# A change to a kernel

A Trainium2 kernel in raw Bass. Each change is traced through the code before it is run; then its result is given, and at the end why.

## The inputs

From the reference program:

~~~python
D_MODEL = 1024
BATCH = 1
SEQ = 512
DEPTH = 1
D_MIX = D_MODEL
ATTN_WIDTH = D_MIX // 2
SSM_WIDTH = D_MIX - ATTN_WIDTH
QK_NOPE_DIM = 128
QK_ROPE_DIM = 64
V_HEAD_DIM = 128
N_ATTN_HEADS = ATTN_WIDTH // V_HEAD_DIM
Q_RANK = D_MODEL // 4
KV_RANK = D_MODEL // 8
ROPE_THETA = 10000.0
Q_BLOCK = 128
SSM_GROUP_CH = 16
SSM_GROUPS = SSM_WIDTH // SSM_GROUP_CH
SSM_STATE = 64
DT_MIN = 1e-3
DT_MAX = 1e-1
EPS = 1e-6
SPLITS = (Q_RANK, KV_RANK, QK_ROPE_DIM, ATTN_WIDTH, SSM_WIDTH, SSM_WIDTH)
D_IN = sum(SPLITS)
DEPTH_2 = 2
HEAD_DIM = 64
N_NSA_HEADS = 8
N_NSA_KV = 2
NSA_GROUP = N_NSA_HEADS // N_NSA_KV
N_FOX_HEADS = 8
MIX_WIDTH = (N_NSA_HEADS + N_FOX_HEADS) * HEAD_DIM
N_BRANCH = 3
CMP_LEN = 32
CMP_STRIDE = 16
CMP_HIDDEN = 256
SEL_BLOCK = 64
SEL_TOPK = 16
WINDOW = 512
SEL_Q_BLOCK = 32
ROPE_THETA_2 = 500000.0
ROPE_DIMS = HEAD_DIM // 4
D_FF = 4 * D_MODEL
NORM_EPS = 1e-6
NEG_INF = -1e30
FORCED_SCORE = 1e4
NSA_Q_COLS = N_NSA_HEADS * HEAD_DIM
def setup_inputs(seed=0):
    out = dict(first_inputs(seed))
    for name, value in second_inputs(seed + 1).items():
        if name != "x":
            out[name + "_2"] = value
    return out
def setup_inputs(seed=0):
    import zlib
    import numpy as np
    out = dict(_drawn_inputs(seed))
    spreads = {}
    factors = {'s5_lam_re': 200.0,
     'b_glu': 8.0,
     'b_nsa_gate_2': 36.326,
     'cmp_pos_k_2': 8.0,
     'cmp_b1_k_2': 64.0,
     'cmp_b2_k_2': 200.0,
     'cmp_b1_v_2': 8.0,
     'cmp_b2_v_2': 6.528,
     's5_lam_im': 24.896,
     's5_log_dt': 26.168,
     's5_b_re': 34.376,
     's5_b_im': 34.432,
     's5_c_re': 34.008,
     's5_c_im': 34.472}
    for name, (base, spread) in spreads.items():
        noise = np.random.default_rng([zlib.crc32(name.encode()), seed]).standard_normal(out[name].shape)
        drawn = base * np.exp(spread * noise) if base else spread * noise
        out[name] = __import__('jax').numpy.asarray(drawn.astype(out[name].dtype))
    for name, factor in factors.items():
        out[name] = (out[name] * factor).astype(out[name].dtype)
    return out
~~~

## The kernel

This version passes the check below. Parts that the changes do not touch are left out, as marked.

~~~python
from contextlib import ExitStack
from collections import namedtuple
import numpy as np
import concourse.bass as bass
from concourse import mybir
F32 = mybir.dt.float32
F32R = mybir.dt.float32r
I32 = mybir.dt.int32
ALU = mybir.AluOpType
ACT = mybir.ActivationFunctionType
AX_X = mybir.AxisListType.X
P = 128
SEQ = 512
D = 1024
T = SEQ // P
KD = D // P
EPS = 1e-6
Q_RANK, KV_RANK, ROPE1 = 256, 128, 64
H1, NOPE, VD = 4, 128, 128
WIDE = 512
G, CH, ST = 32, 16, 64
L = 8
NC = SEQ // L
NQ, GQ = 4, 8
# ... lines 25 to 68 left out
    half = HD // 4 // 2
# ... lines 70 to 76 left out
def swap_matrix(block, half, sign=1.0):
# ... lines 78 to 111 left out
ONE_SEMS = (
    "par_in par_ps par dt_e par_exp "
    "u_ps u_sb uT_ps uT gs_ps gs za_ps za_sq za_rstd zn znT_ps znT ga_ps ga "
    "bglu_in angle trig rope_done "
    "bc_in cT_ps cT b_bar m1 m1T_ps w1T m3 tap_ps tap_sb taps toep st_ps turn_sb tables turned state y_ps yp "
    "ge geT_ps geT glu_ps glu_x glu_s glu_y mixer_sq mixer_rstd ssm_o "
    "latent_ps score_hi rq score_lo v1 "
    "a_s_ps a_min a_exp a_pT_ps a_pT a_o_ps a_o at_o "
    "m1ix_ps mix1_act m1ix wo_lo").split()
# ... lines 121 to 127 left out
DQ = 2 * GQ
NK = L + 1
def one_units(a, unit, colblock, quad, t_blocks, sem):
# ... lines 131 to 133 left out
    quad("gs", [((0, 512), t_blocks(w, (c_gs, c_gs + 512)))], sem.gs_ps, T)
    quad("za", [((0, 448), t_blocks(w, (c_q, 448)))], sem.za_ps, T)
    quad("ga", [((0, 512), t_blocks(w, (c_ga, c_ga + 512)))], sem.ga_ps, T)
# ... lines 137 to 144 left out
    for half in range(2):
        quad(f"wo{half}", [((0, 512), t_blocks(a["w_out"][0], (512 * half, 512 * half + 512)))], sem.out_ps, 6 + 2 * half)
def build(nc, a, out, first=True, second=True):
# ... lines 148 to 160 left out
    with ExitStack() as ctx:
        sem = namedtuple("Semaphores", names)(*[ctx.enter_context(nc.semaphore("s_" + n)) for n in names])
# ... lines 163 to 172 left out
        WR = sb("WR", NS, 1024)
# ... lines 174 to 182 left out
        neghalf = sb("neghalf", T)
# ... lines 184 to 247 left out
        R_PRE1, R_QN, R_KVN, R_AO, R_SO = 0, 8, 10, 11, 15
# ... lines 249 to 459 left out
        def norm_rstd(pool, v, t):
# ... lines 461 to 463 left out
            pool_link(nc.gpsimd.tensor_scalar(ms[:, t:t + 1], ss[:, t:t + 1], 1.0 / D, EPS, ALU.mult, ALU.add))
            nc.gpsimd.tensor_tensor(rstd[:, t:t + 1], ms[:, t:t + 1], neghalf[:, 0:1], ALU.pow).then_inc(sem.rstd, 1)
# ... lines 466 to 483 left out
        def norm_evacuate_one(engine, queue, t, half):
            i = 2 * t + half
            queue.wait_ge(sem.xT, i + 1)
            for k in range(4):
                src = ps[norm_bank(0, t, half)][:, P * k:P * k + P].rearrange("p (c i) -> p i c", i=L)
                dst = HT[:, 4 * half + k, :].rearrange("p (i c) -> p i c", i=L)[:, :, t * (P // L):(t + 1) * (P // L)]
# ... lines 490 to 537 left out
        def post_factor(pool, w, t):
            pool.wait_ge(sem.post_sq, 8 * w + order_of(w).index((t, 1)) + 1)
            if w:
                pool.wait_ge(sem.x_new, T * (w - 1) + t + 1)
            pool_link(nc.gpsimd.tensor_tensor(pms[:, t:t + 1], pss[:, t, 0:1], pss[:, t, 1:2], ALU.add))
            pool_link(nc.gpsimd.tensor_scalar(pms[:, t:t + 1], pms[:, t:t + 1], 1.0 / D, EPS, ALU.mult, ALU.add))
            nc.gpsimd.tensor_tensor(prstd[:, t:t + 1], pms[:, t:t + 1], neghalf[:, 0:1], ALU.pow)\
# ... lines 545 to 552 left out
        def post_add(dve, w, t):
            dve.wait_ge(sem.post_rstd, T * w + t + 1)
            dve.wait_ge(sem.post_y, 8 * w + order_of(w).index((t, 1)) + 1)
# ... lines 556 to 622 left out
        def dve_link(ins, eng=nc.vector):
            chains["dve"] += 1
            ins.then_inc(sem.dve_chain, 1)
            eng.wait_ge(sem.dve_chain, chains["dve"])
        def pool_link(ins, eng=nc.gpsimd):
            chains["pool"] += 1
            ins.then_inc(sem.pool_chain, 1)
            eng.wait_ge(sem.pool_chain, chains["pool"])
# ... lines 631 to 634 left out
        if first:
            GA, GS = carve(0, T, WIDE), carve(2048, T, WIDE)
            ZT = carve(4096, 4, SEQ)
            YP = carve(6144, T, WIDE)
# ... lines 639 to 643 left out
            M1 = carve(15616, DQ, L * CH)
# ... lines 645 to 647 left out
            CC, SS_ = carve(19840, DQ, NC), carve(20864, DQ, NC)
# ... lines 649 to 665 left out
            TN = nc.alloc_sbuf_tensor_at("TN", [P, DQ * NC], F32, offset=at_ff)[:].rearrange("p (g c) -> p g c", g=DQ)
            DEC = [BIG[:, 8192:8704], nc.alloc_sbuf_tensor_at("DEC1", [P, GQ * NC], F32, offset=at_ff + 4 * 1024)[:]]
            C8, S8 = (v.rearrange("p (g n) -> p g n", n=L) for v in (cos2, sin2))
# ... lines 669 to 674 left out
            QR, V1 = carve(12288, 2, SEQ), carve(13312, T, WIDE)
            COS1, SIN1 = BIG[:, 15360:15872], BIG[:, 15872:16384]
            O1 = carve(16384, T, WIDE)
            PR1, PT1 = carve(18432, 2, SEQ), carve(19456, 2, SEQ)
            YG, GT_ = carve(20480, T, WIDE), carve(22528, 4, SEQ)
            GTMP, BGLU = carve(24576, 2, WIDE), BIG[:, 25600:26112]
# ... lines 681 to 692 left out
            ass, ams, ars = sb("ass", 2, T), sb("ams", T), sb("ars", 2, T)
# ... lines 694 to 718 left out
        def one_pe(pe):
# ... lines 720 to 733 left out
            def gs(m, k_from=0, k_to=KD):
                if k_from == 0:
                    pe.wait_ge(*((sem.dt_e, 2), (sem.hT, 8), (sem.uT, 4), (sem.uT, 4))[m])
                natural("gs", BANK_GS[m], m, 512, sem.gs_ps, k_from, k_to)
            def za(m, k_from=0, k_to=KD):
                if k_from == 0:
                    pe.wait_ge(sem.gs, m + 1)
                natural("za", BANK_ZA[m], m, 448, sem.za_ps, k_from, k_to)
            def zT(m):
                pe.wait_ge(sem.zn, m + 1)
                for k in range(4):
                    last = nc.tensor.transpose(ps[BANK_ZA[m]][:, P * k:P * k + P], ZN[:, m % 2, P * k:P * k + P], ident[:])
                last.then_inc(sem.znT_ps, 1)
            def ga(m, k_from=0, k_to=KD):
                if k_from == 0:
                    pe.wait_ge(*((sem.znT, 1), (sem.znT, 2), (sem.znT, 3), (sem.ga, 1))[m])
                natural("ga", BANK_GA[m], m, 512, sem.ga_ps, k_from, k_to)
            for m in range(T):
                natural("u", m, m, 512, sem.u_ps)
            s5_pe_c(pe, 0)
            turn_rows(pe)
            pe.wait_ge(sem.u_sb, T)
            for b in range(4):
                for g in range(8):
                    last = nc.tensor.transpose(ps[b][:, NC * g:NC * g + NC], U8[:, 8 * b + g, :], ident[0:NC, 0:NC])
                last.then_inc(sem.uT_ps, 1)
            gs(0, 0, 2)
            pe.wait_ge(sem.uT, 4)
            s5_pe_front(pe, 0, 0)
            gs(0, 2, 4)
# ... lines 764 to 813 stand in the diff
            attention_pe(pe)
            mix_pe(pe)
        def s5_pe_c(pe, q):
            pe.wait_ge(sem.bc_in, N_BC * (q + 1))
            if q:
                pe.wait_ge(sem.tap_sb, q)
            for j in range(4):
                last = nc.tensor.transpose(ps[4][:, P * j:P * j + P], CN[:, j, :], ident[:])
            last.then_inc(sem.cT_ps, 1)
        def s5_pe_front(pe, q, d):
            pe.wait_ge(sem.m1, 2 * q + d + 1)
            if q:
                pe.wait_ge(sem.turned, 4 * q)
            for b in (2 * d, 2 * d + 1):
# ... lines 828 to 840 left out
        def s5_pe_taps(pe, q):
            pe.wait_ge(sem.m3, 2 * q + 2)
            pe.wait_ge(sem.cT, q + 1)
            pe.wait_ge(sem.b_bar, q + 1)
            for b in range(2):
                for part in range(3):
                    for j in range(4):
                        g = 4 * b + j
                        rows = slice(32 * j, 32 * j + CH)
                        lo, hi = ps[4][rows, 240 * b:240 * b + P], ps[4][rows, 240 * b + P:240 * b + 240]
                        if part == 0:
                            last = nc.tensor.matmul(lo, BB[:, GQ + g, :], M3[:, GQ + g, CH:NK * CH], start=True, stop=True)
                        elif part == 1:
                            last = nc.tensor.matmul(lo[:, P - CH:P], BB[:, g, :], M3[:, g, 0:CH], start=False, stop=True,
                                                    skip_group_check=True)
                        else:
                            last = nc.tensor.matmul(hi, BB[:, g, :], M3[:, g, CH:L * CH], start=True, stop=True)
            last.then_inc(sem.tap_ps, 1)
        def s5_pe_outputs(pe, q):
            pe.wait_ge(sem.toep, 128 * (q + 1))
            pe.wait_ge(sem.turned, 4 * (q + 1))
            if q:
                pe.wait_ge(sem.yp, q)
            for j in range(GQ // 2):
                for part in range(3):
                    for i in range(2):
# ... lines 867 to 873 left out
                        else:
                            last = nc.tensor.matmul(y, SV[:, GQ + g, 1:NC + 1], M3[:, GQ + g, 0:L * CH], start=False, stop=True,
# ... lines 876 to 894 left out
        def latent_pe(pe):
            wq = arrived(pe, "uq")
            pe.wait_ge(sem.turned, 4 * NQ)
            pe.wait_ge(sem.znT, T)
            for h in range(H1):
                if h == 2:
                    pe.wait_ge(sem.ga, 3)
# ... lines 902 to 911 left out
                last.then_inc(sem.latent_ps, 1)
            wk = arrived(pe, "ukv")
            for h in range(H1):
                pe.wait_ge(sem.score_lo, h + 1)
                nc.tensor.matmul(ps[h][:], wk[:, 256 * h:256 * h + P], ZT[:, 2, :], start=True, stop=True).then_inc(sem.latent_ps, 1)
            for r in range(3):
                if r == 0:
                    pe.wait_ge(sem.ga, T)
                else:
                    pe.wait_ge(sem.rq, r)
                nc.tensor.matmul(ps[ROPE_BANK[r]][:], swap1[:], KRT if r == 0 else QR[:, r - 1, :], start=True, stop=True)\
                    .then_inc(sem.latent_ps, 1)
            wvv = wk.rearrange("p (h c) -> p h c", h=H1)[:, :, NOPE:NOPE + VD]
            for m in range(T):
# ... lines 926 to 932 stand in the diff
            pe.wait_ge(sem.v1, T)
            pe.wait_ge(sem.score_lo, 2 * H1 + 1 + H1)
            for u in range(NU1 + 4):
                if u < NU1:
                    h, m = u // T, u % T
                    if u >= 3:
                        pe.wait_ge(sem.a_exp, u - 2)
                    tok = slice(P * m, P * m + P)
                    product(ps[u % 3][:], [QN_R[:, h, tok], QN_LO[:, h, tok]], [KN_R[:, h, :], KN_LO[h]], True, False)
                    o = 64 * (h % 2)
                    nc.tensor.matmul(ps[u % 3][:], QS[:, h, tok], KR_HL[:, 0, :], start=False, stop=False)
                    nc.tensor.matmul(ps[u % 3][:], QS[o:o + 64, h, tok], KR_HL[o:o + 64, 1, :], start=False, stop=True)\
                        .then_inc(sem.a_s_ps, 1)
# ... lines 946 to 955 left out
                if u in SSM_TURN:
                    m = SSM_TURN.index(u)
                    pe.wait_ge(sem.ssm_o, m + 1)
                    if m:
                        pe.wait_ge(sem.m1ix, m)
                    for k in range(4):
                        last = nc.tensor.transpose(ps[7][:, P * k:P * k + P], YG[:, m, P * k:P * k + P], ident[:])
                    last.then_inc(sem.m1ix_ps, 1)
                w = u - 3
                if 0 <= w < NU1:
                    h, m = w // T, w % T
                    pe.wait_ge(sem.a_pT, w + 1)
                    if m == 0 and h >= 2:
                        pe.wait_ge(sem.a_o, h - 1)
                    for b in range(T):
                        last = nc.tensor.matmul(ps[5 + h % 2][:, P * m:P * m + P], PT1[:, w % 2, P * b:P * b + P],
                                                V1[:, b, P * h:P * h + P], start=(b == 0), stop=(b == T - 1))
                    last.then_inc(sem.a_o_ps, 1)
        WO_HI_COUNT, MIX1_HI_COUNT = (1, 2, 3, 4, 9, 10, 11, 12), (5, 6, 7, 8, 13, 14, 15, 16)
        def wo_parts(i):
            half, pair = WO_ORDER[i]
            u = by_name[f"wo{half}"]
            return WO_HI[i][:], WR_R[:, u.slot + pair, :], WR[:, u.slot + pair, :], u
        def wo_hi(act, i):
            hi, lo, whole, u = wo_parts(i)
            act.wait_ge(wring[u.slot], u.landed)
            nc.scalar.activation(hi, whole, ACT.Copy).then_inc(sem.mix1_act, 1)
        def wo_lo(pool, i):
            hi, lo, whole, u = wo_parts(i)
            pool.wait_ge(sem.mix1_act, WO_HI_COUNT[i])
            nc.gpsimd.tensor_tensor(lo, whole, hi.bitcast(F32), ALU.subtract).then_inc(sem.wo_lo, 1)
        def mix1_parts(v, m, k0):
            return v[:, k0:k0 + 4, :].rearrange("p k (c i) -> p k i c", i=L)[:, :, 2 * m:2 * m + 2, :]
        def mix1_hi(act, i, bank, row, k0):
            act.wait_ge(sem.m1ix_ps, i + 1)
            dst = mix1_parts(HT_R, i % T, k0)
            for k in range(4):
                last = nc.scalar.activation(dst[:, k, :, :], ps[bank][:, P * k:P * k + P].rearrange("p (i c) -> p i c", i=2), ACT.Copy,
                                            scale=cols[:, row + k:row + k + 1])
            last.then_inc(sem.mix1_act, 1)
        def mix_pe(pe):
            def half_product(e, k0):
                t, half = MIX_ORDER[e]
                for k in range(k0, k0 + 4):
                    i = WO_ORDER.index((half, k // 2))
                    pe.wait_ge(sem.wo_lo, i + 1)
# ... lines 1002 to 1009 left out
            for m in range(T):
                pe.wait_ge(sem.at_o, m + 1)
# ... lines 1012 to 1025 left out
        TT2 = nc.vector.tensor_tensor
# ... lines 1027 to 1055 left out
        def one_params(dve):
# ... lines 1057 to 1081 left out
            while n < L:
# ... lines 1083 to 1094 left out
        def one_phases(dve):
            _, UC, US, EA = one_params_names()
            nc.vector.tensor_copy(DECAY, EA[:, L, :])
            step = lambda s: [(W_LOW, W_HIGH)[s // 3][:, 256 * (s % 3) + P * i:256 * (s % 3) + P * i + P] for i in range(2)]
            c, w = step(0)
            nc.vector.tensor_copy(c.rearrange("p (a g) -> p a g", a=2), UC[:, L, None, :].to_broadcast([P, 2, DG]))
            nc.vector.tensor_copy(w[:, 0:DG], US[:, L, :])
            dve_link(TS(w[:, DG:], US[:, L, :], -1.0, None, ALU.mult))
# ... lines 1103 to 1109 left out
            both = cs2[:].rearrange("p (a n) -> p a n", n=L)
# ... lines 1111 to 1147 left out
        def s5_weights(dve, q):
            if q:
                dve.wait_ge(sem.m1T_ps, 4 * q)
            for d in range(2):
                s5_inputs(q, d).then_inc(sem.m1, 1)
                dve.wait_ge(sem.m1, 2 * q + d + 1)
        def s5_inputs(q, d):
            step = slice(L - 1, None, -1) if d == 0 else slice(0, L)
# ... lines 1156 to 1158 left out
            ar, ai = (by_group(v, q, d)[:, :, step][:, :, :, None].to_broadcast([P, GQ, L, CH]) for v in (AR, AI))
            bb, bw = (v[:, b_, None, :].to_broadcast([P, GQ, L, CH]) for v in (BB, BW))
# ... lines 1161 to 1164 left out
        def s5_taps_basis(dve, q):
            dve.wait_ge(sem.uT_ps, 4)
            if q:
                dve.wait_ge(sem.y_ps, q)
            dve.wait_ge(sem.cT, q + 1)
            for d in range(2):
                s5_powers(q, d).then_inc(sem.m3, 1)
                dve.wait_ge(sem.m3, 2 * q + d + 1)
# ... lines 1173 to 1180 left out
            TT2(m, ar, c1, ALU.mult)
            dve_link(TT2(t, ai, c2, ALU.mult))
            return TT2(M3[:, b_, :].rearrange("p g n -> p (g n)"), M3[:, b_, :].rearrange("p g n -> p (g n)"),
                       TMP[:, 0:GQ * NK * CH], ALU.add)
        def s5_scans(dve, q):
            flat = lambda v: v.rearrange("p g c -> p (g c)")
            both = lambda d: slice(GQ * d, GQ * d + GQ)
            dve.wait_ge(sem.tables, 2 * q + 2)
            dve.wait_ge(sem.turn_sb, 4 * q + 2)
            TT2(flat(SA), flat(CC), psum[:, 0:2, :].rearrange("p a n -> p (a n)"), ALU.mult)
            dve_link(TT2(flat(TN), flat(TN), flat(SS_), ALU.mult))
            TT2(flat(TN), flat(SA), flat(TN), ALU.add).then_inc(sem.turned, 2)
            dve.wait_ge(sem.turned, 4 * q + 2)
            for d in range(2):
# ... lines 1195 to 1213 stand in the diff
            for t in range(T):
                norm_evacuate_one(nc.vector, dve, t, 0)
                if t + 2 < T:
                    norm_scale(dve, 0, t + 2)
            one_rates(dve)
            one_params(dve)
            one_phases(dve)
            s5_b_bar(dve, 0)
            s5_weights(dve, 0)
# ... lines 1223 to 1231 stand in the diff
                    s5_b_bar(dve, q + 1)
# ... lines 1233 to 1240 stand in the diff
            dve_link(TS(ang, ANG[:, 1, :], col[:, 0:1], None, ALU.mult))
            reduce_angle(ang, ROT[:, 0, :], ROT[:, 1, :]).then_inc(sem.angle, 1)
            for h in range(H1):
                dve.wait_ge(sem.score_hi, h + 1)
                nc.vector.scalar_tensor_tensor(QN_LO[:, h, :], ps[h][:], -SCALE1, QN_R[:, h, :].bitcast(F32), ALU.mult, ALU.subtract)\
                    .then_inc(sem.score_lo, 1)
            dve.wait_ge(sem.trig, NK + 4)
            TS(SIN1, SIN1, col[:, 1:2], None, ALU.mult).then_inc(sem.angle, 1)
            dve.wait_ge(sem.angle, 2)
            for h in range(H1):
                dve.wait_ge(sem.score_hi, H1 + h + 1)
                TT2(KN_LO[h], ps[h][:], KN_R[:, h, :].bitcast(F32), ALU.subtract).then_inc(sem.score_lo, 1)
            def rope_lo(r):
                if r == 0:
# ... lines 1255 to 1285 left out
            for u in range(NU1 + 4):
                if u < NU1:
                    dve.wait_ge(sem.a_s_ps, u + 1)
                    if u >= 4:
                        dve.wait_ge(sem.a_exp, u - 3)
                    nc.vector.tensor_reduce(mn[:, u % 4:u % 4 + 1], ps[u % 3][:], AX_X, ALU.min).then_inc(sem.a_min, 1)
                z = u - 2
                if 0 <= z < NU1:
                    dve.wait_ge(sem.a_pT_ps, z + 1)
                    if z >= 2:
                        dve.wait_ge(sem.a_o_ps, z - 1)
                    nc.vector.tensor_copy(PT1[:, z % 2, :], ps[3 + z % 2][:]).then_inc(sem.a_pT, 1)
                if 4 <= u < 4 + T:
                    m = u - 4
# ... lines 1300 to 1307 stand in the diff
                    dve.wait_ge(sem.a_exp, z + 1)
                    r = rg[:, h % 3, 0:4]
                    dve_link(nc.vector.reciprocal(r, rs[:, 4 * h:4 * h + 4]))
                    dve.wait_ge(sem.a_o_ps, z + 1)
                    for m in range(T):
                        last = TS(O1[:, m, P * h:P * h + P], ps[5 + h % 2][:, P * m:P * m + P], r[:, m:m + 1], None, ALU.mult)
# ... lines 1314 to 1320 stand in the diff
                mix1_copy(dve, 4 + m, AT_BANK[m], R_AO, 0)
            mix_to_norm_dve(dve, 0, HL_IN, lambda i: split_lo(dve, 0, i))
        def mix1_copy(dve, i, bank, row, k0):
            dve.wait_ge(sem.at_o if k0 == 0 else sem.ssm_o, T)
            dve.wait_ge(sem.mix1_act, MIX1_HI_COUNT[i])
            hi, lo = mix1_parts(HT_R, i % T, k0), mix1_parts(MIX1_LO, i % T, k0)
            for k in range(4):
                last = nc.vector.scalar_tensor_tensor(lo[:, k, :, :], ps[bank][:, P * k:P * k + P].rearrange("p (i c) -> p i c", i=2),
                                                      cols[:, row + k:row + k + 1], hi[:, k, :, :].bitcast(F32), ALU.mult, ALU.subtract)
            last.then_inc(sem.m1ix, 1)
        def glu_gate(dve, m):
            dve.wait_ge(sem.glu_s, m + 1)
            TT2(YG[:, m, :], YG[:, m, :], GTMP[:, m % 2, :], ALU.mult).then_inc(sem.glu_y, 1)
        def one_act(act, post_gain):
# ... lines 1335 to 1348 left out
            def decays(q):
                act.wait_ge(sem.par, 2)
                if q:
                    act.wait_ge(sem.state, 2 * q)
# ... lines 1353 to 1357 left out
            def phases_head(q):
                act.wait_ge(sem.par, 2)
                if q:
                    act.wait_ge(sem.turned, 4 * q)
                mine = lambda v: four(v)[:, :, GQ * q:GQ * q + GQ, :]
                nc.scalar.activation(four(CC)[:, :, :, 0:8], mine(C8), ACT.Copy)
                nc.scalar.activation(four(SS_)[:, :, :, 0:8], mine(S8), ACT.Copy).then_inc(sem.tables, 1)
            for m in range(T):
                if m == 3:
                    phases_head(0)
# ... lines 1368 to 1373 left out
            def turned_c(q):
                act.wait_ge(sem.cT_ps, q + 1)
                if q:
                    act.wait_ge(sem.m3, 2 * q)
                nc.scalar.activation(C1_.rearrange("p a n -> p (a n)"), ps[4][:, 0:256], ACT.Copy, scale=col[:, 3:4])
                nc.scalar.activation(C2_.rearrange("p a n -> p (a n)"), ps[4][:, 256:512], ACT.Copy, scale=-1.0).then_inc(sem.cT, 1)
# ... lines 1380 to 1387 left out
            def states_turned(q):
                for d in range(2):
                    act.wait_ge(sem.st_ps, 2 * q + d + 1)
                    if q:
                        act.wait_ge(sem.turned, 4 * q)
                    src = ps[d][:].rearrange("p (g c) -> p g c", g=GQ)
                    nc.scalar.activation(TN[0:ST, GQ * d:GQ * d + GQ, :], src[ST:P], ACT.Copy)
                    nc.scalar.activation(TN[ST:P, GQ * d:GQ * d + GQ, :], src[0:ST], ACT.Copy, scale=-1.0).then_inc(sem.turn_sb, 1)
            def sums_turned(q, d):
                act.wait_ge(sem.state, 2 * q + d + 1)
                src = SA[:, GQ * d:GQ * d + GQ, :]
                nc.scalar.activation(TN[0:ST, GQ * d:GQ * d + GQ, :], src[ST:P], ACT.Copy)
                nc.scalar.activation(TN[ST:P, GQ * d:GQ * d + GQ, :], src[0:ST], ACT.Copy, scale=-1.0).then_inc(sem.turn_sb, 1)
            def taps_out(q):
                act.wait_ge(sem.tap_ps, q + 1)
                for j in range(4):
# ... lines 1404 to 1422 stand in the diff
                    for half in range(2):
                        src = ps[5][NC * half:NC * half + NC, :].rearrange("p (j m i n) -> p i m j n", j=4, m=T, i=2)
                        c = CH * GQ * q
                        dst = YP[NC * i:NC * i + NC, :, c:c + CH * GQ].rearrange("p m (j h n) -> p h m j n", j=4, h=2)
                        last = nc.scalar.activation(dst[:, half, :, :, :], src[:, i, :, :, :], ACT.Copy)
                last.then_inc(sem.yp, 1)
            def gs(m):
                act.wait_ge(sem.gs_ps, m + 1)
                nc.scalar.activation(GS[:, m, :], ps[BANK_GS[m]][:], ACT.Silu).then_inc(sem.gs, 1)
            def ga(m):
                act.wait_ge(sem.ga_ps, m + 1)
                nc.scalar.activation(GA[:, m, :], ps[BANK_GA[m]][:], ACT.Silu).then_inc(sem.ga, 1)
            def za(m):
                act.wait_ge(sem.za_ps, m + 1)
                src, z = ps[BANK_ZA[m]], ZN[:, m % 2, :]
                if m:
                    act.wait_ge(sem.za_rstd, m)
                act_link(nc.scalar.activation(JUNK_Z[:, 0:256], src[:, 0:256], ACT.Square, accum_out=zss[:, 0:1]))
                nc.scalar.activation(JUNK_Z[:, 0:128], src[:, 256:384], ACT.Square, accum_out=zss[:, 1:2]).then_inc(sem.za_sq, 1)
                act.wait_ge(sem.za_sq, m + 1)
                if m >= 2:
                    act.wait_ge(sem.znT_ps, m - 1)
                nc.scalar.activation(z[:, 384:448], src[:, 384:448], ACT.Copy)
                nc.scalar.activation(z[:, 448:512], src[:, 384:448], ACT.Copy)
                act.wait_ge(sem.za_rstd, m + 1)
                nc.scalar.activation(z[:, 0:256], src[:, 0:256], ACT.Copy, scale=zrs[:, m, 0:1])
                nc.scalar.activation(z[:, 256:384], src[:, 256:384], ACT.Copy, scale=zrs[:, m, 1:2]).then_inc(sem.zn, 1)
            def zT(m):
                act.wait_ge(sem.znT_ps, m + 1)
                src = ps[BANK_ZA[m]]
                for k in range(4):
                    last = nc.scalar.activation(ZT[:, k, P * m:P * m + P], src[:, P * k:P * k + P], ACT.Copy,
                                                scale=cols[:, R_QN + k:R_QN + k + 1] if k < 3 else 1.0)
                last.then_inc(sem.znT, 1)
            turned_c(0)
            for b in range(4):
                act.wait_ge(sem.uT_ps, b + 1)
                nc.scalar.activation(UT[:, 8 * b:8 * b + 8, :], ps[b][:].rearrange("p (g c) -> p g c", g=8), ACT.Copy).then_inc(sem.uT, 1)
# ... lines 1461 to 1509 stand in the diff
            nc.scalar.activation(SIN1, ROT[:, 0, :], ACT.Sin).then_inc(sem.trig, 1)
            nc.scalar.activation(COS1, ROT[:, 1, :], ACT.Sin).then_inc(sem.trig, 1)
            act.wait_ge(sem.yp, NQ)
            nc.scalar.activation(YG, YP, ACT.Gelu_apprx_tanh).then_inc(sem.ge, 1)
            for h in range(H1):
                act.wait_ge(sem.latent_ps, h + 1)
                nc.scalar.activation(QN_R[:, h, :], ps[h][:], ACT.Copy, scale=-SCALE1).then_inc(sem.score_hi, 1)
            for r in range(2):
                act.wait_ge(sem.latent_ps, H1 + r + 1)
                nc.scalar.activation(QR[:, r, :], ps[4 + r][:], ACT.Copy, scale=-SCALE1).then_inc(sem.rq, 1)
            for h in range(H1):
                act.wait_ge(sem.latent_ps, H1 + 2 + h + 1)
                nc.scalar.activation(KN_R[:, h, :], ps[h][:], ACT.Copy).then_inc(sem.score_hi, 1)
# ... lines 1523 to 1536 left out
            for m in range(T):
                act.wait_ge(sem.glu_x, m + 1)
                nc.scalar.activation(GTMP[:, m % 2, :], GTMP[:, m % 2, :], ACT.Sigmoid).then_inc(sem.glu_s, 1)
            for u in range(NU1):
                act.wait_ge(sem.a_min, u + 1)
                if u >= 2:
                    act.wait_ge(sem.a_pT_ps, u - 1)
                nc.scalar.activation(PR1[:, u % 2, :], ps[u % 3][:], ACT.Exp, bias=mn[:, u % 4:u % 4 + 1], scale=-1.0,
                                     accum_out=rs[:, u:u + 1]).then_inc(sem.a_exp, 1)
                if 1 <= u <= T:
                    m = u - 1
                    act.wait_ge(sem.glu_y, m + 1)
                    if m:
                        act.wait_ge(sem.mixer_sq, m)
# ... lines 1551 to 1558 stand in the diff
            for m in range(T):
                act.wait_ge(sem.a_o, H1 + m)
                act.wait_ge(sem.mixer_sq, T + m)
                nc.scalar.activation(JUNK1, O1[:, m, :], ACT.Square, accum_out=ass[:, 1, m:m + 1]).then_inc(sem.mixer_sq, 1)
            wo_hi(act, 6)
            wo_hi(act, 7)
# ... lines 1565 to 1570 stand in the diff
            def za(m):
                pool.wait_ge(sem.za_sq, m + 1)
                pool_link(nc.gpsimd.tensor_scalar(zms[:, 0:1], zss[:, 0:1], 1.0 / Q_RANK, EPS, ALU.mult, ALU.add))
                pool_link(nc.gpsimd.tensor_scalar(zms[:, 1:2], zss[:, 1:2], 1.0 / KV_RANK, EPS, ALU.mult, ALU.add))
                nc.gpsimd.tensor_tensor(zrs[:, m, :], zms, neghalf[:, 0:2], ALU.pow).then_inc(sem.za_rstd, 1)
            def taps(q):
                pool.wait_ge(sem.dt_e, 2)
                pool.wait_ge(sem.tap_sb, q + 1)
                pool_link(nc.gpsimd.tensor_tensor(DK, ident[0:CH, None, 0:CH].to_broadcast([CH, GQ, CH]),
                                                  DT_[:, GQ * q:GQ * q + GQ, None].to_broadcast([CH, GQ, CH]), ALU.mult))
                nc.gpsimd.tensor_tensor(KT[:, :, P - CH:P], KT[:, :, P - CH:P], DK, ALU.add).then_inc(sem.taps, 1)
            taps(0)
            taps(1)
# ... lines 1584 to 1600 stand in the diff
        PAIRS = [(kind, j) for j in range(NH // 2) for kind in ("sel", "win")] + [("fox", j) for j in range(NH // 2)]
        def group_of(u):
            pair = u // 4
            return pair // 2 if pair < NH else pair - NH // 2
        def last_unit(group):
            return 8 * group + 7 if group < NH // 2 else 4 * (group + NH // 2) + 3
        def q_of(kind, h, t):
            tok = slice(P * t, P * t + P)
            if kind == "fox":
                return fq[0:HD + 2, h, tok]
            o = HD * (h % 2)
            return qrT[o:o + HD, h // 2, tok]
        def k_of(kind, h, n):
            if kind == "fox":
# ... lines 1615 to 1922 left out
        def two_act(act, l, post_gain):
# ... lines 1924 to 2010 left out
            for u in range(NU2 + 4):
# ... lines 2012 to 2030 left out
                if u == NU2 + 3:
                    post_gain(w0, a["g_post_mix_2"][l:l + 1, :])
                if u in MIX_HI:
                    mix_hi(MIX_HI.index(u))
                if u in OUT_SPLITS:
                    split_hi(act, l, J_OUT + OUT_SPLITS.index(u))
# ... lines 2037 to 2105 left out
            post_gain(w0 + 1, a["g_post_mlp_2"][l:l + 1, :])
# ... lines 2107 to 2134 left out
        def two_dve(dve, l):
# ... lines 2136 to 2258 left out
            for u in range(NU2 + 6):
# ... lines 2260 to 2270 left out
                if u - 1 in OUT_SPLITS:
                    split_lo(dve, l, J_OUT + OUT_SPLITS.index(u - 1))
# ... lines 2273 to 2371 left out
        def two_pool(pool, l):
# ... lines 2373 to 2410 left out
            for u in range(NU2):
                scale_unit(u)
                if u in MIX_LO:
                    mix_lo(MIX_LO.index(u))
# ... lines 2415 to 2417 left out
            for p in range(NPAIR):
                if p:
                    part = lambda i: U_ALL[p % 3][:, 256 * i:256 * i + 256]
                    pool.wait_ge(sem.u_act, N_ACT * l + 5 * p + 3)
                    pool_link(nc.gpsimd.tensor_tensor(part(S1), A21_[:, p % 2, :], part(A22), ALU.add))
                    pool_link(nc.gpsimd.tensor_tensor(part(S2), part(S1), part(A11), ALU.subtract))
# ... lines 2424 to 2432 left out
            for f in range(F_PLAIN, NF):
                pool.wait_ge(sem.u_act, N_ACT * l + relu_number(f))
                r, i = relu[f % 2], f - F_PLAIN
                pool_link(nc.gpsimd.tensor_tensor(r, r, r, ALU.mult))
                pool.wait_ge(sem.prod, step_done(l, 19 if i < 3 else NSTEP - 1))
                pool_link(nc.gpsimd.tensor_copy(uT_hi[:, i, :], r))
# ... lines 2439 to 2465 left out
        if first:
            vectors1 += [(R_PRE1, a["pre_norm_g"][0]), (R_QN, a["q_norm_g"][0]), (R_KVN, a["kv_norm_g"][0]),
                        (R_AO, a["attn_out_g"][0]), (R_SO, a["ssm_out_g"][0])]
# ... lines 2469 to 2518 left out
        def _(sp):
# ... lines 2520 to 2523 left out
            for u in units:
                if u.name == "za":
# ... lines 2526 to 2529 left out
                if u.name == "ga":
# ... lines 2531 to 2533 left out
                if u.name == "glu":
                    sp.wait_ge(sem.small_in, N_EARLY)
                    sp.wait_ge(sem.turned, 4 * NQ)
# ... lines 2537 to 2561 left out
        def _(pool):
            nc.gpsimd.memset(neghalf[:], -0.5).then_inc(sem.const_set, 1)
# ... lines 2564 to 2577 left out
        def _(act):
            act.dma_start(ident[:], a["c_ident"]).then_inc(sem.consts_in, 16)
            def post_gain(w, src):
                if w:
                    act.wait_ge(sem.post_y, 8 * w)
                act.dma_start(postg[:], src.to_broadcast([P, D])).then_inc(sem.postgain_in, 16)
            if first:
                load_rows(act, rows1, vectors1)
                one_act(act, post_gain)
            if second:
                act.wait_ge(sem.cols_ready, B1 + 1)
                act.wait_ge(sem.small_in, N_SMALL)
                for l in range(DEPTH):
                    two_act(act, l, post_gain)
# ... lines 2592 to 2625 left out
_INS = ["x", "positions", "pre_norm_g", "w_in", "q_norm_g", "w_uq", "kv_norm_g", "w_ukv", "attn_out_g",
        "s5_lam_re", "s5_lam_im", "s5_log_dt", "s5_b_re", "s5_b_im", "s5_c_re", "s5_c_im", "s5_d",
        "w_glu", "b_glu", "ssm_out_g", "w_out", "post_norm_g",
# ... lines 2629 to 2648 left out
~~~

## The check

Each version is built for the chip and then run in the instruction-level simulator with its race detector on. The run must end, and the outputs must be finite and agree with the reference within bounds. A version can fail by a data race, a semaphore race, a deadlock, NaN or inf, wrong values, a read of memory that it has not written, or a refusal by the build. The simulator fills memory that was never written with NaN and refuses most reads of bytes that still belong to an earlier tile. The race detector takes semaphore waits and drains, with what follows from them, as order. Queue order serves between TensorE's matmuls and transposes, except in the row-tile case below; on another engine it does not order a compute instruction's write after an earlier compute instruction's read, whatever the distance. It also counts as data races, when nothing orders them, two engines on one PSUM bank and 32-partition quadrant, reads included; two matmuls from different row tiles of one tiling mode into one bank and quadrant; and two Pool instructions in which different Q7 cores both read or both write the same 16 partitions, the cores being counted from each operand's start partition. A wait on an engine's compute instruction covers its earlier compute instructions. Most reads of SBUF or PSUM bytes last written under another tensor's name are refused, padding included.

## Change 1, to the kernel above

~~~diff
--- before.py
+++ after.py
@@ -764,50 +764,50 @@
             s5_pe_front(pe, 0, 1)
             gs(0, 4, 6)
             s5_pe_states(pe, 0)
+            s5_pe_taps(pe, 0)
             gs(0, 6, 8)
-            gs(1, 0, 2)
-            s5_pe_taps(pe, 0)
-            gs(1, 2, 8)
+            gs(1)
             gs(2)
+            gs(3, 0, 3)
             s5_pe_outputs(pe, 0)
+            s5_pe_c(pe, 1)
             s5_pe_front(pe, 1, 0)
-            s5_pe_c(pe, 1)
-            gs(3, 0, 2)
+            gs(3, 3, 6)
             s5_pe_front(pe, 1, 1)
-            gs(3, 2, 4)
+            gs(3, 6, 8)
             s5_pe_states(pe, 1)
-            gs(3, 4, 8)
             za(0, 0, 3)
             s5_pe_taps(pe, 1)
             za(0, 3, 8)
             za(1)
-            za(2, 0, 3)
+            zT(0)
+            za(2)
+            za(3, 0, 2)
             s5_pe_outputs(pe, 1)
-            zT(0)
+            zT(1)
+            s5_pe_c(pe, 2)
             s5_pe_front(pe, 2, 0)
-            s5_pe_c(pe, 2)
-            za(2, 3, 5)
+            za(3, 2, 5)
             s5_pe_front(pe, 2, 1)
-            za(2, 5, 8)
+            za(3, 5, 8)
             s5_pe_states(pe, 2)
-            za(3, 0, 4)
-            zT(1)
-            za(3, 4, 8)
+            zT(2)
+            ga(0, 0, 2)
             s5_pe_taps(pe, 2)
-            ga(0)
-            zT(2)
-            ga(1, 0, 5)
+            ga(0, 2, 8)
+            zT(3)
+            ga(1)
+            ga(2, 0, 4)
             s5_pe_outputs(pe, 2)
+            s5_pe_c(pe, 3)
             s5_pe_front(pe, 3, 0)
-            s5_pe_c(pe, 3)
-            zT(3)
-            ga(1, 5, 8)
+            ga(2, 4, 6)
             s5_pe_front(pe, 3, 1)
-            ga(2, 0, 2)
+            ga(2, 6, 8)
             s5_pe_states(pe, 3)
-            ga(2, 2, 8)
+            ga(3, 0, 2)
             s5_pe_taps(pe, 3)
-            ga(3)
+            ga(3, 2, 8)
             s5_pe_outputs(pe, 3)
             latent_pe(pe)
             glu_pe(pe)
@@ -926,7 +926,7 @@
                 pe.wait_ge(sem.score_lo, H1 + m + 1)
                 nc.tensor.matmul(ps[m][:], ZT[:, 2, P * m:P * m + P], wvv, start=True, stop=True).then_inc(sem.latent_ps, 1)
         NU1 = H1 * T
-        SSM_TURN, SSM_COPY = (9, 11, 13, 15), (10, 12, 14, 16)
+        SSM_TURN, SSM_HI, SSM_LO = (6, 9, 12, 15), (7, 10, 13), (8, 11, 14, 17)
         AT_BANK = (2, 3, 7, 6)
         def attention_pe(pe):
             pe.wait_ge(sem.geT, T)
@@ -1195,19 +1195,19 @@
                 nc.vector.tensor_tensor_scan(flat(SA[:, both(d), :]), DEC[d], flat(TN[:, both(d), :]), 0.0, ALU.mult, ALU.add)\
                     .then_inc(sem.state, 1)
         def s5_main(dve, q):
-            flat = lambda v, d: v[:, GQ * d:GQ * d + GQ, :].rearrange("p g c -> p (g c)")
             of = lambda v, d: v[:, GQ * d:GQ * d + GQ, :]
             states = lambda d: SV[:, GQ * d:GQ * d + GQ, 1 - d:NC + 1 - d]
             rotated = lambda d: states(d)[:, :, ::-1] if d else states(d)
             if q:
                 dve.wait_ge(sem.y_ps, q)
+            dve.wait_ge(sem.state, 2 * q + 2)
             for d in range(2):
-                dve.wait_ge(sem.state, 2 * q + d + 1)
-                dve.wait_ge(sem.turn_sb, 4 * q + d + 3)
                 TT2(rotated(d), of(CC, d), of(SA, d), ALU.mult)
-                dve_link(TT2(flat(TN, d), flat(TN, d), flat(SS_, d), ALU.mult))
+            dve.wait_ge(sem.turn_sb, 4 * q + 4)
+            dve_link(TT2(TN.rearrange("p g c -> p (g c)"), TN.rearrange("p g c -> p (g c)"), SS_.rearrange("p g c -> p (g c)"), ALU.mult))
+            for d in range(2):
                 TT2(rotated(d), rotated(d), of(TN, d), ALU.subtract).then_inc(sem.turned, 1)
-                dve.wait_ge(sem.turned, 4 * q + d + 3)
+            dve.wait_ge(sem.turned, 4 * q + 4)
         def one_dve(dve):
             norm_scale(dve, 0, 0)
             norm_scale(dve, 0, 1)
@@ -1223,9 +1223,9 @@
             dve.wait_ge(sem.xT, 2 * T)
             nc.vector.memset(SV[:, 0:GQ, 0:1], 0.0)
             nc.vector.memset(SV[:, GQ:DQ, NC:NC + 1], 0.0)
+            s5_taps_basis(dve, 0)
             s5_phases(dve, 0)
             copy_cols(dve)
-            s5_taps_basis(dve, 0)
             for q in range(NQ):
                 s5_scans(dve, q)
                 if q + 1 < NQ:
@@ -1233,8 +1233,8 @@
                 s5_main(dve, q)
                 if q + 1 < NQ:
                     s5_weights(dve, q + 1)
+                    s5_taps_basis(dve, q + 1)
                     s5_phases(dve, q + 1)
-                    s5_taps_basis(dve, q + 1)
             dve.wait_ge(sem.small_in, N_EARLY)
             ang = ANG[:, 0, :]
             dve_link(nc.vector.tensor_copy(ANG[:, 1, :].rearrange("p (i c) -> p i c", i=L), POS.rearrange("p (c i) -> p i c", i=L)))
@@ -1300,8 +1300,8 @@
                     dve.wait_ge(sem.mixer_rstd, m + 1)
                     nc.vector.scalar_tensor_tensor(YG[:, m, :], YG[:, m, :], ars[:, 0, m:m + 1], GS[:, m, :], ALU.mult, ALU.mult)\
                         .then_inc(sem.ssm_o, 1)
-                if u in SSM_COPY:
-                    mix1_copy(dve, SSM_COPY.index(u), 7, R_SO, 4)
+                if u in SSM_LO:
+                    mix1_copy(dve, SSM_LO.index(u), 7, R_SO, 4)
                 z = u - 4
                 if z >= 0 and z % 4 == 3:
                     h = z // 4
@@ -1314,7 +1314,7 @@
                         if m == T - 1 or h == H1 - 1:
                             last.then_inc(sem.a_o, 1)
             for m in range(T):
-                dve.wait_ge(sem.mixer_rstd, T + m + 1)
+                dve.wait_ge(sem.mixer_rstd, T + m // 2 + 1)
                 nc.vector.scalar_tensor_tensor(O1[:, m, :], O1[:, m, :], ars[:, 1, m:m + 1], GA[:, m, :], ALU.mult, ALU.mult)\
                     .then_inc(sem.at_o, 1)
             for m in range(T):
@@ -1404,19 +1404,13 @@
                     last = nc.scalar.activation(KT.rearrange("p (b j) n -> p j b n", j=4)[:, j, :, :],
                                                 ps[4][32 * j:32 * j + CH, 0:480].rearrange("p (b n) -> p b n", b=2), ACT.Copy)
                 last.then_inc(sem.tap_sb, 1)
-            def toeplitz(q, half):
+            def toeplitz(q):
                 act.wait_ge(sem.taps, q + 1)
                 if q:
                     act.wait_ge(sem.y_ps, q)
-                for i in range(4 * half, 4 * half + 4):
+                for i in range(L):
                     c = CH * (L - 1 - i)
                     act.dma_start(TT[CH * i:CH * i + CH, :, :], KT[:, :, c:c + P]).then_inc(sem.toep, 16)
-            def middle(q):
-                taps_out(q)
-                sums_turned(q, 0)
-                toeplitz(q, 0)
-                sums_turned(q, 1)
-                toeplitz(q, 1)
             def outputs(q):
                 act.wait_ge(sem.y_ps, q + 1)
                 for i in range(2):
@@ -1461,49 +1455,61 @@
             weights_turned(0, 0)
             weights_turned(0, 1)
             states_turned(0)
+            taps_out(0)
             gs(0)
-            middle(0)
+            toeplitz(0)
+            sums_turned(0, 0)
+            sums_turned(0, 1)
             gs(1)
             gs(2)
+            phases_head(1)
             outputs(0)
-            phases_head(1)
+            turned_c(1)
             weights_turned(1, 0)
-            turned_c(1)
             weights_turned(1, 1)
+            gs(3)
             states_turned(1)
             decays(1)
-            gs(3)
-            middle(1)
+            taps_out(1)
             za(0)
+            toeplitz(1)
+            sums_turned(1, 0)
+            sums_turned(1, 1)
+            zT(0)
             za(1)
+            phases_head(2)
             outputs(1)
-            phases_head(2)
+            zT(1)
+            za(2)
+            turned_c(2)
             weights_turned(2, 0)
-            turned_c(2)
-            zT(0)
             weights_turned(2, 1)
+            za(3)
             states_turned(2)
+            zT(2)
             decays(2)
-            za(2)
-            zT(1)
-            middle(2)
-            za(3)
+            taps_out(2)
+            toeplitz(2)
+            sums_turned(2, 0)
+            sums_turned(2, 1)
+            zT(3)
+            post_gain(0, a["post_norm_g"])
             ga(0)
-            zT(2)
+            phases_head(3)
             outputs(2)
-            phases_head(3)
+            ga(1)
+            turned_c(3)
             weights_turned(3, 0)
-            turned_c(3)
-            zT(3)
             weights_turned(3, 1)
             states_turned(3)
             decays(3)
-            ga(1)
-            post_gain(0, a["post_norm_g"])
-            middle(3)
             ga(2)
+            taps_out(3)
+            toeplitz(3)
+            sums_turned(3, 0)
+            sums_turned(3, 1)
+            ga(3)
             outputs(3)
-            ga(3)
             act.wait_ge(sem.turned, 4 * NQ)
             act.dma_start(BGLU, a["b_glu"].to_broadcast([P, WIDE])).then_inc(sem.bglu_in, 16)
             act.wait_ge(sem.angle, 1)
@@ -1551,8 +1557,8 @@
                     nc.scalar.activation(JUNK1, YG[:, m, :], ACT.Square, accum_out=ass[:, 0, m:m + 1]).then_inc(sem.mixer_sq, 1)
                 if 5 <= u < 9:
                     wo_hi(act, u - 5)
-                if u in SSM_COPY:
-                    mix1_hi(act, SSM_COPY.index(u), 7, R_SO, 4)
+                if u in SSM_HI:
+                    mix1_hi(act, SSM_HI.index(u), 7, R_SO, 4)
             mix1_hi(act, 3, 7, R_SO, 4)
             wo_hi(act, 4)
             wo_hi(act, 5)
@@ -1565,6 +1571,10 @@
             for m in range(T):
                 mix1_hi(act, 4 + m, AT_BANK[m], R_AO, 0)
             mix_to_norm_act(act, 0, mixed(0), HL_IN, lambda i: split_hi(act, 0, i))
+        def mixer_rstd(pool, o, m0, m1):
+            pool.wait_ge(sem.mixer_sq, T * o + m1)
+            pool_link(nc.gpsimd.tensor_scalar(ams[:, m0:m1], ass[:, o, m0:m1], 1.0 / WIDE, EPS, ALU.mult, ALU.add))
+            nc.gpsimd.tensor_tensor(ars[:, o, m0:m1], ams[:, m0:m1], neghalf[:, 0:m1 - m0], ALU.pow).then_inc(sem.mixer_rstd, 1)
         def one_pool(pool):
             for t in range(T):
                 norm_rstd(pool, 0, t)
@@ -1584,17 +1594,17 @@
             za(0)
             za(1)
             za(2)
+            za(3)
             taps(2)
-            za(3)
             taps(3)
-            for o in range(2):
-                for m in range(T):
-                    pool.wait_ge(sem.mixer_sq, T * o + m + 1)
-                    pool_link(nc.gpsimd.tensor_scalar(ams[:, m:m + 1], ass[:, o, m:m + 1], 1.0 / WIDE, EPS, ALU.mult, ALU.add))
-                    nc.gpsimd.tensor_tensor(ars[:, o, m:m + 1], ams[:, m:m + 1], neghalf[:, 0:1], ALU.pow).then_inc(sem.mixer_rstd, 1)
-                if o == 0:
-                    for i in range(6):
-                        wo_lo(pool, i)
+            for m in range(T):
+                mixer_rstd(pool, 0, m, m + 1)
+            pool.wait_ge(sem.ssm_o, T)
+            for i in range(6):
+                wo_lo(pool, i)
+            mixer_rstd(pool, 1, 0, 2)
+            mixer_rstd(pool, 1, 2, 4)
+            pool.wait_ge(sem.at_o, T)
             wo_lo(pool, 6)
             wo_lo(pool, 7)
             mix_to_norm_pool(pool, 0, HL_IN)
~~~

### Trace

1. Hunks, in the diff's order.
- a. `one_pe`: reorders `gs`, `za`, `zT`, `ga` and the `s5_pe_*` calls; `s5_pe_c` now precedes `s5_pe_front`. Touches ps[4], BANK_GS/ZA/GA, sems cT, m1, m3, zn, znT, ga.
- b. SSM_TURN becomes (6, 9, 12, 15); new SSM_HI (7, 10, 13), SSM_LO (8, 11, 14, 17). Touches ps[7], m1ix_ps, m1ix, mix1_act.
- c. `s5_main`: one TN product over both directions; waits state 2q+2, turn_sb 4q+4, turned 4q+4.
- d, e. DVE: `s5_taps_basis` moves before `s5_phases`.
- f. DVE: `mix1_copy` at SSM_LO.
- g. DVE: O1 scaling waits mixer_rstd at `T + m // 2 + 1`.
- h. ACT: `toeplitz(q)` issues eight DMAs; `middle` removed.
- i. ACT order rewritten.
- j. ACT: `mix1_hi` at SSM_HI.
- k. New `mixer_rstd(pool, o, m0, m1)`: ams, ass, ars, neghalf.
- l. Pool: `za(3)` before `taps(2)`; new waits ssm_o T, at_o T.

2. Hunk c. state gains 2 per quarter. turn_sb gains 2 in `states_turned` and 2 in `sums_turned`, so 4q+4 covers both TN halves. turned gains 2 in `s5_scans` and 1 per d: 4, 8, 12, 16, as before. The subtract reads `rotated(d)` and TN behind `dve_link` on the TN product, which covers the earlier multiplies. Both subtracts write disjoint SV groups; the closing wait at 4q+4 takes both increments. Operands are SBUF views.

3. Hunk h. toep gains 8 × 16 = 128 per quarter, matching `128 * (q + 1)`. The waits on taps q+1 and y_ps q survive. `taps_out(q+1)` rewrites KT after tap_ps q+2, which PE issues after `s5_pe_outputs(q)` and its toep wait.

4. Quarter 0, can PE, ACT and DVE block each other? PE `s5_pe_taps(0)` needs m3 ≥ 2 from `s5_taps_basis(0)`, which waits uT_ps 4 and cT 1, both earlier. ACT: `taps_out(0)`, `gs(0)` (gs_ps 1, right after the taps), `toeplitz(0)` (Pool `taps(0)`, tap_sb 1), `sums_turned` (state, from `s5_scans(0)`, turn_sb 2 already given). PE `s5_pe_outputs(0)` gets toep 128 and turned 4. `phases_head(1)` waits turned 4, given by `s5_main(0)`. `s5_phases` and `weights_turned` are left out. Every printed wait here has an earlier giver.

5. ps[4]: `s5_pe_c(q)` waits tap_sb q, so the tap copy is finished; `s5_pe_taps(q)` waits cT q+1, so `turned_c(q)` has read it. ACT `turned_c(1)` waits cT_ps 2 and m3 2. DVE `s5_taps_basis(1)` waits cT 2, and ACT reaches `turned_c(1)` after `outputs(0)` (y_ps 1), which needs nothing from `s5_phases(1)`. No cycle appears.

6. Quarter 1, za and zT. Pool order: taps(0), taps(1), za(0), za(1), za(2), za(3), taps(2), taps(3).
- ACT `taps_out(1)` gives tap_sb 2; Pool taps(1) finishes, then za(0) meets ACT `za(0)`; zn = 1.
- PE za(0), za(1) (gs ≥ 2), zT(0) (zn 1); ACT `zT(0)` follows, then `za(1)` (za_rstd 1, then 2); zn = 2.
- PE za(2) (gs 3), za(3, 0, 2) needs gs 4; ACT `gs(3)` comes earlier and gs_ps 4 arrives before `s5_pe_states(1)`.
- PE `s5_pe_outputs(1)`, then zT(1) (zn 2). ACT `za(2)` waits znT_ps 1 before writing ZN slot 0; `za(3)` waits znT_ps 2 for slot 1.
- Pool za(3) needs za_sq 4 from ACT `za(3)`, which precedes `taps_out(2)`; taps(2) follows. The moved Pool call matches ACT's order.

7. Quarters 2 and 3. PE zT(2) needs zn 3, from ACT `za(2)`. ga(0, 0, 2) waits znT 1; zT(3) zn 4; ga(1) znT 2; ga(2, 0, 4) znT 3, given by ACT `zT(2)` before `taps_out(2)`; ga(3, 0, 2) waits ga 1 from ACT `ga(0)`. ACT `zT(3)` (znT_ps 4) comes after `sums_turned(2, ·)`, independent of later PE work. ACT `ga(2)` needs ga_ps 3, given before `s5_pe_states(3)`; `ga(3)` needs ga_ps 4, given before `s5_pe_outputs(3)`. BANK_GS, BANK_ZA and BANK_GA are left out; their guarding waits are unchanged, and the open accumulation groups interleave with the same kinds of calls as before.

8. `latent_pe` overwrites ps[h] and ps[4 + r]; `outputs(3)` reads ps[5] and now comes after `ga(3)`. Does the old wait on ga cover it? `h == 2` waits ga 3 and `r == 0` waits ga T. Formerly `outputs(3)` preceded `ga(3)`, so ga ≥ 4 covered the ps[5] read; now it does not. The first write of ps[5] (QR, r = 1) came before the ga T wait in both versions, so its guard lies in lines 902 to 911, which are left out. The later rope matmuls follow score_lo waits, which follow score_hi, issued by ACT after `outputs(3)`: covered.

9. Hunks b, f, j, with NU1 = 16.
- mix1_act order on ACT: wo_hi at u = 5, 6, 7, 8, `mix1_hi` at u = 7, 10, 13, then after the loop.
- At u = 7 the code runs `wo_hi(act, 2)` first, then `mix1_hi(act, 0)`; at u = 8 `wo_hi(act, 3)`.
- Counts: wo_hi0 = 1, wo_hi1 = 2, wo_hi2 = 3, mix1_hi0 = 4, wo_hi3 = 5, mix1_hi1 = 6, mix1_hi2 = 7, mix1_hi3 = 8.
- Constants stay WO_HI_COUNT (1, 2, 3, 4, …), MIX1_HI_COUNT (5, 6, 7, 8, …).
- `mix1_copy(0)` waits 5: covers mix1_hi0 (4), merely later. `wo_lo(3)` waits 4, which is now mix1_hi0, while wo_hi3 is count 5. Is `hi` read before `wo_hi(3)` writes it? Pool first waits ssm_o T, raised by DVE at u = 7; that says nothing about ACT's u = 8.

10. Progress check before following that. `mix1_copy` waits ssm_o T, raised at DVE u = 7, before u = 8. PE u = 6 waits ssm_o 1 (DVE u = 4, mixer_rstd 1, ACT u = 1). ACT u = 7 waits m1ix_ps 1 from PE u = 6. DVE u = 8 waits mix1_act 5 from ACT u = 8, which needs a_min 9, issued earlier in DVE u = 8. PE u = 9 waits m1ix 1; u = 12 m1ix 2 (DVE 11, ACT 10); u = 15 m1ix 3 (DVE 14, ACT 13); DVE 17 waits 8, after ACT's loop. Nothing hangs.

11. `wo_lo(3)` in full: `pool.wait_ge(sem.mix1_act, WO_HI_COUNT[3])` = 4, then `tensor_tensor(lo, whole, hi.bitcast(F32), subtract)` reads WO_HI[3] and writes `lo`, an alias of `whole` in WR. `wo_hi(3)` writes WO_HI[3] and reads `whole`. Pool's earlier waits: mixer_sq 4 (ACT u = 4), ssm_o 4 (DVE u = 7, whose waits reach a_exp 4 and, via a_pT_ps 6, ACT u = 5), mix1_act 1 to 4. None reaches ACT u = 8. In the old order the fourth increment was wo_hi3 itself. The two instructions now have no order on WO_HI[3] or on the WR slot.

12. Hunks g, k, l. mixer_rstd counts 1 to 4 for o = 0, then 5 and 6; DVE waits 5, 5, 6, 6, matching pairs (0, 2) and (2, 4) behind mixer_sq 6 and 8. neghalf has T = 4 columns, fully set. ams[:, 0:2] is rewritten after ssm_o 4, which follows mixer_rstd 4, so the earlier pow reads are covered. `wo_lo(4)`, `wo_lo(5)` wait 9, 10, given before ACT's O1 squares. at_o T precedes `wo_lo(6)` and depends only on mixer_rstd 6.

13. Weighing. The missing order of step 11 holds on every schedule: ACT's write of WO_HI[3] and Pool's read conflict, as do ACT's read and Pool's write of the WR slot. Pool could meet unwritten WO_HI[3] bytes first, but that needs Pool to finish three large subtracts before ACT's next unit, so the race detector is the likelier report. No deadlock was found. The forecast is a data race.

Verdict before the run: it fails with a data race (chance of passing: 5 in 100).

### Result

The version failed with a data race.

~~~text
RaceCondition: Single-core race (core 0)
READ(WR) without proper synchronization with prior op WRITE(WR_R_50) which is Pool instruction #51, but this READ is only synchronized with Pool instructions through #47.
Prior Instruction I-848 :  PL TensorTensor wait:S[s_mix1_act]>=4 out=[dt.float32r@WR_R_50_set+7168:[[8192, 128], [1, 1024]]] in=[dt.float32@WR_set+7168:[[8192, 128], [1, 1024]], dt.float32@WO_HI3_91_set:[[1024, 128], [1, 1024]]] op=AluOpType.subtract  update:S[s_wo_lo]++1
Current Instruction I-2390 : ACT Activation wait:S[s_wring4]>=64 out=[dt.float32r@WO_HI3_91_set:[[1024, 128], [1, 1024]]] in=[dt.float32@WR_set+7168:[[8192, 128], [1, 1024]], 0, 1, 0] func=ActivationFunctionType.Copy  update:S[s_mix1_act]++1
~~~

## Trying a fix

Steps 9 and 11 found it: Pool's I-848, `wo_lo(3)`, waits `s_mix1_act` >= 4, while I-2390 is ACT's `wo_hi(3)` on WO_HI3_91 and WR+7168, raising count 5. Both count tables must follow the new ACT order; `MIX1_HI_COUNT[0]` becomes 4.

~~~diff
--- before.py
+++ after.py
@@ -972,5 +972,5 @@
                                                 V1[:, b, P * h:P * h + P], start=(b == 0), stop=(b == T - 1))
                     last.then_inc(sem.a_o_ps, 1)
-        WO_HI_COUNT, MIX1_HI_COUNT = (1, 2, 3, 4, 9, 10, 11, 12), (5, 6, 7, 8, 13, 14, 15, 16)
+        WO_HI_COUNT, MIX1_HI_COUNT = (1, 2, 3, 5, 9, 10, 11, 12), (4, 6, 7, 8, 13, 14, 15, 16)
         def wo_parts(i):
             half, pair = WO_ORDER[i]
~~~

Count 5 orders `wo_lo(3)` after ACT's write of WO_HI[3] and its read of the WR slot. Count 4 still puts `mix1_copy(0)` behind `mix1_hi(0)`; all other counts match the printed ACT order. Pool holds up nothing that ACT needs to reach u = 8, so no deadlock arises. The remaining risk is a second race in the reordered phases, scratch buffers or banks, whose lines are left out. A pass is likely. Chance of passing: 84 in 100.

The patched version passed the check.

The pass confirms that the two corrected tables suffice in the simulator; it was not run on a chip. The forecast's "Pool holds up nothing that ACT needs to reach u = 8" holds: DVE u = 7 waits `mixer_rstd` 4 from Pool, but Pool gives it before `wo_lo(0)`. The patch gives up no part of the change. `MIX1_HI_COUNT[0]` = 5 was already safe; no run tested either entry alone.

## Why change 1 failed

The check takes semaphore waits and drains as order, so a wait protects only the instruction that makes the counted increment and what is ordered before it. Before the change all four early `wo_hi` calls preceded any `mix1_hi`, so count 4 was `wo_hi(3)` itself. A chip would be exposed too (not run): the Trainium skill, "Trainium Architecture — The Big Picture", states that engines synchronize only through semaphores, so Pool could subtract a stale `hi` and overwrite weights that ACT copies.

The trace in hindsight. Step 9's recount and step 11's conflict on the WR slot decided it. Step 11's "via a_pT_ps 6, ACT u = 5" is unproven: the `ssm_o` increment at DVE u = 7 does follow that wait, but the PE transposes behind `a_pT_ps` are left out. Step 13 thought Pool going first the less likely case; the message has Pool first, and it was still reported as a race. Step 8's ps[5] doubt and steps 4 and 7 rested on left-out lines; the patched version keeps those orders and passes, which settles them for the simulator only.

To carry over. When calls that increment one shared semaphore are reordered on an engine, recount the position of every increment and compare it with each hard-coded wait count that names it.
